# A change to a kernel

A Trainium2 kernel in raw Bass. Each change is traced through the code before it is run; then its result is given, and at the end why.

## The inputs

From the reference program:

~~~python
D_MODEL = 1024
BATCH = 1
SEQ = 512
DEPTH = 2
N_MIXERS = 2
D_FF = 4 * D_MODEL
NORM_EPS = 1e-6
GLA_HEADS = 4
GLA_DK = D_MODEL // 2 // GLA_HEADS
GLA_DV = D_MODEL // GLA_HEADS
GLA_GATE_RANK = 16
GLA_TAU = 16.0
GLA_CHUNK = 64
GLA_IN = 2 * GLA_HEADS * GLA_DK + 2 * D_MODEL + GLA_GATE_RANK
DIFF_HEADS = 8
DIFF_DH = D_MODEL // DIFF_HEADS // 2
DIFF_DV = 2 * DIFF_DH
DIFF_IN = 3 * D_MODEL
ROPE_THETA = 500000.0
ROPE_DIM = DIFF_DH // 4
Q_BLOCK = 128
N_GLA = (DEPTH + 1) // 2
N_DIFF = DEPTH // 2
DEPTH_2 = 1
CHUNK = 64
A_HEADS = 4
A_HEAD_DIM = 128
A_WIDTH = A_HEADS * A_HEAD_DIM
A_KV_RANK = 128
IDX_HEADS = 8
IDX_DIM = 64
TOPK_MAX = 256
B_HEADS = 4
B_KEY_DIM = 128
B_VAL_DIM = 128
B_WIDTH = B_HEADS * B_VAL_DIM
B_FORGET = B_HEADS * B_KEY_DIM
D_MIX = A_WIDTH + B_WIDTH
REL_BUCKETS = 32
REL_MAX_DIST = 256
DEEPNORM_ALPHA = (2.0 * DEPTH_2) ** 0.25
DEEPNORM_BETA = (8.0 * DEPTH_2) ** -0.25
LN_EPS = 1e-5
RMS_EPS = 1e-6
_drawn_inputs = setup_inputs
def setup_inputs(seed=0):
    out = dict(first_inputs(seed))
    for name, value in second_inputs(seed + 1).items():
        if name != "x":
            out[name + "_2"] = value
    return out
def setup_inputs(seed=0):
    import zlib
    import numpy as np
    out = dict(_drawn_inputs(seed))
    spreads = {}
    factors = {'gla_b_a': 4.622,
     'gla_b_r': 8.0,
     'gla_norm_g': 5.562,
     'diff_subln_g': 5.791,
     'w_uk_2': 3.377,
     'kv_norm_g_2': 8.0,
     'rel_bias_2': 8.0,
     'lb_logits_2': 5.344,
     'hgrn_norm_g_2': 5.994,
     'ln_b_2': 2.869}
    for name, (base, spread) in spreads.items():
        noise = np.random.default_rng([zlib.crc32(name.encode()), seed]).standard_normal(out[name].shape)
        drawn = base * np.exp(spread * noise) if base else spread * noise
        out[name] = __import__('jax').numpy.asarray(drawn.astype(out[name].dtype))
    for name, factor in factors.items():
        out[name] = (out[name] * factor).astype(out[name].dtype)
    return out
~~~

## The kernel

This version passes the check below. Parts that the changes do not touch are left out, as marked.

~~~python
import math
from contextlib import ExitStack
import numpy as np
import concourse.bass as bass
# ... lines 5 to 11 stand in the diff
ACT = mybir.ActivationFunctionType
AX = mybir.AxisListType
P = 128
T = 512
# ... lines 16 to 30 left out
CON = {"ident": (0, 128), "tri": (128, 128), "scan": (256, 512), "lev": (768, 7 * 128),
       "rot": (1664, 128), "adm": (1792, 128), "cau": (1920, 128), "freq": (2048, 1), "ropem": (2049, 1)}
NCON = 2050
# ... lines 34 to 47 left out
        self.new, self.sems, self.count, self.table, self.engine, self.order = new, {}, {}, {}, "", 0
# ... lines 49 to 51 left out
        self.engine, self.order = engine, 0
# ... lines 53 to 56 left out
    def done(self, name, *key):
        stage = self.STAGES.get(name.split("_")[0])
        of = f"{stage}_{self.engine}" if stage else name
        self.order += 1
        return self.count_up(of, name, key, 1, self.engine, self.order)
# ... lines 62 to 68 left out
    def at(self, name, *key):
        return (name, key) + self.table.get((name, key), ("", 0, "", 0))
# ... lines 71 to 76 left out
    def wait_ge(self, *events):
        if not self.real:
            return
        for name, key, of, value, engine, order in events:
            assert value > 0, (name, key)
            if value <= self.value.get(of, 0) or engine and order <= self.order.get(engine, 0):
                continue
            self.op.wait_ge(self.sig.sem(of), value)
            self.value[of] = value
            if engine:
                self.order[engine] = order
class Ring:
# ... lines 89 to 92 left out
    def take(self, key, *ends):
        i = self.n % len(self.bufs)
        self.n += 1
        self.place[key] = i
        before, self.ends[i] = self.ends.get(i, self.first), ends
        return self.bufs[i], [self.sig.at(*e) for e in before]
# ... lines 99 to 102 left out
FIRST = 7
BANKS = {0: 0, 1: 2, 2: 3, 3: 4, 4: 5, 5: 6, 6: 1}
def slot_of(b):
    return b if b < FIRST else b % 3
def before(b):
    return {FIRST: 1, FIRST + 1: 2, FIRST + 2: 0}.get(b, b - 3) if b >= FIRST else None
def bank_before(b):
    return {FIRST: 6, FIRST + 1: 0}.get(b, b - 2) if b >= FIRST else None
# ... lines 111 to 119 left out
for _h in range(4):
    _n = 1 + 6 * _h
    _first = [6, 6, 8, 8, 7, 6, 6] if _h == 0 else [_n, _n + 1, _n + 2, _n + 3, _n + 3, _n + 4, _n + 5]
    GLA_TASKS += [(_first[0], "v", (_h, 0), 1), (_first[1], "v", (_h, 1), 1), (_first[2], "ks", _h, 1)]
    GLA_TASKS += [(_first[3], "head", _h, 4)] + ([(_first[4], "gates", _h + 1, 1)] if 0 < _h < 3 else [])
    GLA_TASKS += [(_first[5], "r", (_h, 0), 1), (_first[6], "r", (_h, 1), 1)]
# ... lines 126 to 132 stand in the diff
                  "q": [(_n, "q", _h, 1)], "i": [(_n, "i", _h, 1), (_n, "rec", _h, 9)], "qa": [(_n, "qa", _h, 1)],
                  "ga": [(_n, "ga", _h, 1)], "gb": [(_n, "gb", _h, 1), (_n, "gate", _h, 3)]}[_kind]
    TWO_TASKS += [(_n, "att", _n - 23, 7)] if 23 <= _n < 27 else []
ADA_AT = {}
for _b in list(range(FIRST, GLA_WO + 6)) + list(range(MLP0, MLP0 + 64)):
# ... lines 138 to 140 left out
def top_rounds():
    left, out = {}, {}
    for n in range(6, 28):
        for i, slot in ((1, 6), (2, 8), (3, 10)):
            if n == slot:
# ... lines 146 to 153 left out
def build(nc, D, out):
    ctx = ExitStack()
    with ctx:
        sig = Signals(lambda n: ctx.enter_context(nc.semaphore(n)))
        at, done, landed = sig.at, sig.done, sig.landed
        def sb(name, shape, dt=F, c=ctx):
            return c.enter_context(nc.sbuf_tensor("sb_" + name, shape, dt))
        X = sb("X", [P, 8, T])
        Hh, Hl = sb("Hh", [P, 8, T], R), sb("Hl", [P, 8, T], R)
        Oh, Ol = sb("Oh", [P, 8, T], R), sb("Ol", [P, 8, T], R)
        Wh, Wl = sb("Wh", [P, 3, 8, 128], R), sb("Wl", [P, 3, 8, 128], R)
        RAW = sb("RAW", [P, 3, 1024])
# ... lines 166 to 173 stand in the diff
        epsb = sb("epsb", [P, 2])
        CB = sb("CB", [P, 1024])
        relb = sb("relb", [32, 4])
# ... lines 177 to 181 left out
        PS = ctx.enter_context(nc.psum_tensor("PS", [P, 8, T], F))
        ada_ctx, gla_ctx, diff_ctx = ExitStack(), ExitStack(), ExitStack()
        ARW = sb("ARW", [P, 3, 1024], c=ada_ctx)
        with gla_ctx:
            qd, ki, ksT, sct = (sb(n, [P, 2, T], c=gla_ctx) for n in ("qd", "ki", "ksT", "sct"))
            gvT, rg = sb("vT", [P, 2, 4, 256], c=gla_ctx), sb("rg", [P, 2, 2, T], c=gla_ctx)
            GS = sb("S", [P, 7, 256], c=gla_ctx)
# ... lines 189 to 192 left out
        with diff_ctx:
            dvT = sb("dvT", [P, 3, 4, 128], c=diff_ctx)
            RC, RSn = sb("ropec", [P, T], c=diff_ctx), sb("ropes", [P, T], c=diff_ctx)
            QK = sb("QK", [P, 2, 2, T], c=diff_ctx)
            WK = sb("WK", [P, 14, T], c=diff_ctx)
            dst = sb("st", [P, 8, 8], c=diff_ctx)
# ... lines 199 to 203 left out
        WL = [Wl[:, n] for n in range(3)] + [OV(Ol, n) for n in range(4)]
        CPS = PS[:, 0:2, :].rearrange("p a t -> p (a t)")
# ... lines 206 to 216 left out
        FB = sb("FB", [P, 6, T])
# ... lines 218 to 222 left out
        scr = nc.dram_tensor("scr", (4, 128, 640), F, kind="Internal").ap()
        bank = lambda b: PS[:, BANKS.get(b, b % 2), :]
        ada_buf = lambda s: s % 11 if s < 16 else (s - 16) % 3
# ... lines 226 to 231 stand in the diff
        TB = Ring(sig, [PS[:, i, :] for i in (2, 3)], ("evac_a", 1), ("evac_a", 2))
        G45 = Ring(sig, [PS[:, i, :] for i in (4, 5)], ("evac_d", 3), ("evac_d", 4))
        G456 = Ring(sig, [PS[:, i, :] for i in (4, 5, 6)])
        TA = Ring(sig, [TMA[:, i, :] for i in range(5)])
        TD = Ring(sig, [TMD[:, i, :] for i in range(2)], ("cact",))
        TP = Ring(sig, [TMD[:, i, :] for i in range(2)], ("c_t",))
        LAT, LSQ = TMD[:, 0, :], TMD[:, 1, :]
        WA = Ring(sig, [WK[:, i, :] for i in range(11)])
# ... lines 240 to 242 left out
        PB = Ring(sig, [x[:, h, :] for h in range(3) for x in (SH, vT)])
# ... lines 244 to 246 left out
        rings = (IX, SG, TB, G45, G456, TA, TD, TP, WA, WP, WD, FR, PB, PT)
        V = lambda n, j=0, k=1: vec[:, VEC[n][0] + j:VEC[n][0] + j + k]
        C = lambda n: con[:, CON[n][0]:CON[n][0] + CON[n][1]]
        ident = C("ident")
# ... lines 251 to 266 left out
        PLAN = [(D["w_a"], 16)]
# ... lines 268 to 281 left out
        def sync_program(e):
            def weights(b):
                if b >= BLOCKS:
                    return
                src, m = PLAN[b]
                if b >= FIRST:
                    e.wait_ge(at("w_lo", before(b)))
                e.op.dma_start(RAWS[slot_of(b)][:, 0:8 * m], src).then_inc(*landed(f"raw{slot_of(b)}", b))
# ... lines 290 to 293 left out
            def slot(b):
                weights(b + 3)
                if b in ADA_AT:
                    ada(ADA_AT[b])
            def bias_table(h):
                ap = scr[h]
                skew = bass.AP(tensor=ap.tensor, offset=ap.offset + 127, ap=[[639, 128], [1, 512]])
                e.op.dma_start(TBIAS[h], skew).then_inc(*landed(f"bias{h}", h))
# ... lines 302 to 364 left out
        def pe_program(e):
            mm = e.op.matmul
# ... lines 367 to 370 left out
            def add_k(b, k, rhs, first, last):
# ... lines 372 to 376 left out
                ins = mm(to[0:m, :], WL[si][:, k, 0:m], hi[:, k, :], start=False, stop=last)
# ... lines 378 to 383 left out
            def turned(to, src, n=4):
                for i in range(n):
                    ins = e.op.transpose(to[:, i * 128:(i + 1) * 128], src[:, i * 128:(i + 1) * 128], ident)
# ... lines 387 to 403 left out
            for n in range(2):
                ins = mm(PS[:, n, :], ones[0:1, :], CB[0:1, n * T:(n + 1) * T], start=True, stop=True)
# ... lines 406 to 427 left out
            def gla_scores(h):
# ... lines 429 to 431 left out
                for t in range(4):
                    ts = slice(t * 128, (t + 1) * 128)
                    ins = mm(to[:, ts], ki[:, b, ts], qd[:, b, ts], start=True, stop=True)
                ins.then_inc(*done("g_sc", h))
            def gla_states(h, n0):
# ... lines 437 to 440 left out
                for par in range(2):
                    e.wait_ge(*free[par])
                    lo = 64 * par
                    for n in [n for n in ns if n % 2 == par]:
                        w = (n - n0) // 2 * 256
                        ins = mm(to[par][:, w:w + 256], four(ksT[:, b, :])[lo:lo + 64, n // 2, :],
                                 gvT[:, b][lo:lo + 64, n // 2, :], start=True, stop=True)
                    ins.then_inc(*done("g_kv", h, n0, par))
            def gla_out(h):
# ... lines 450 to 455 left out
                for v in range(2):
                    vs = slice(v * 128, (v + 1) * 128)
                    for t in range(4):
                        to = PS[:, 6 + v, t * 128:(t + 1) * 128]
                        mm(to, gvT[:, b, t, vs], sct[:, b, t * 128:(t + 1) * 128], start=True, stop=False)
                        for n in (2 * t, 2 * t + 1):
                            if n > 0:
                                u = 64 * (n % 2)
                                ins = mm(to[:, u:u + 64], GS[:, n - 1, vs], qd[:, b, n * 64:(n + 1) * 64],
                                         start=False, stop=n % 2 == 1)
                ins.then_inc(*done("g_o", h))
            def gla_tick(n):
                for kind, a, step in due(GLA_TASKS, n):
                    if kind == "v":
                        to, free = TB.take(("gv",) + a, ("g_v",) + a)
                        e.wait_ge(at("evac_a", GLA + 6 * a[0] + a[1]), at("con"), *free)
# ... lines 472 to 508 left out
            def mlp(first, i, tick):
# ... lines 510 to 516 left out
                for g in range(4):
# ... lines 518 to 521 left out
                    for d in range(8):
# ... lines 523 to 526 left out
                                e.wait_ge(at("o_lo", first + 16 * g, k))
                                add_k(b, k, (Oh, Ol), k == 0, k == 7)
                        else:
                            project(b, (Oh, Ol))
# ... lines 531 to 559 stand in the diff
                turned(to, WA.buf(("p1", h, i)), i + 1).then_inc(*done("d_pt", h, i))
            def diff_weigh(h, i):
                e.wait_ge(at("d_pT", h, i), at("d_v", h))
                if h:
                    e.wait_ge(at("d_on", h - 1))
                for s in range(i + 1):
                    ins = mm(PS[:, 7, i * 128:(i + 1) * 128], dvT[:, h % 3, s, :],
                             WA.buf(("pT", h, i))[:, s * 128:(s + 1) * 128], start=s == 0, stop=s == i)
                ins.then_inc(*done("d_o", h, i))
            def diff_tick(n):
                for kind, a, step in due(DIFF_TASKS, n):
                    if kind == "rope":
                        h, j = a
                        to, free = TB.take(("rot",) + a, ("d_q3",) + a)
                        e.wait_ge(at("evac_a", DIFF + 3 * h + j), *free)
                        mm(to, C("rot"), WA.buf(("q",) + a), start=True, stop=True).then_inc(*done("d_rot", *a))
                    elif kind == "v":
                        to, free = TB.take(("dv", a), ("d_v", a))
# ... lines 578 to 599 stand in the diff
            for b in (DIFF, DIFF + 1):
                open_block(b)
            for k in range(8):
                e.wait_ge(at("h_lo", 2, k))
# ... lines 604 to 613 left out
            def rel_bias(b):
# ... lines 615 to 617 left out
                for h in range(4):
                    mm(PS[:, 4 + h, :], rb[:, h, :], hot[:, 0:512], start=True, stop=True)
                to, free = TB.take("rel", ("rel_copy", 4))
                e.wait_ge(*free)
                for h in range(4):
                    ins = mm(to[:, h * 128:(h + 1) * 128], rb[:, h, :], hot[:, 512:640], start=True, stop=True)
                ins.then_inc(*done("rel_pe"))
            mlp(MLP1, 3, rel_bias)
            stat(4)
            def index_scores(i, heads):
                L = 128 * (i + 1)
# ... lines 629 to 634 left out
            def index_step(step):
                if step == 1:
                    to, free = TB.take("iw", ("iwt",))
                    e.wait_ge(at("evac_a", TWO + 4), *free)
                    for i in range(4):
                        ins = e.op.transpose(to[:, i * 8:(i + 1) * 8], FB[64:72, 1, i * 128:(i + 1) * 128],
                                             ident[64:72, 64:72])
                    ins.then_inc(*done("iw"))
                index_scores((step + 1) // 2, range(0, 4) if step % 2 else range(4, 8))
            def level(h, lv):
# ... lines 645 to 651 left out
                for t in range(4):
                    ts = slice(t * 128, (t + 1) * 128)
                    ins = mm(to[:, ts], left[:, ts], right[:, ts], start=True, stop=True)
                ins.then_inc(*done("r_lev", h, lv))
            def rec_step(h, step):
# ... lines 657 to 670 left out
                elif step == 7:
                    to, free = zip(*(G456.take(("rst", h, par), ("r_copy", h, par)) for par in range(2)))
                    e.wait_ge(at("r_ks", h), at("i_v", h))
                    for par in range(2):
                        e.wait_ge(*free[par])
                        lo = 64 * par
                        for n in [n for n in range(7) if n % 2 == par]:
                            ins = mm(to[par][:, n // 2 * 128:(n // 2 + 1) * 128],
                                     four(TA.buf(("b2", h)))[lo:lo + 64, n // 2, :],
                                     four(vT[:, h, :])[lo:lo + 64, n // 2, :], start=True, stop=True)
                        ins.then_inc(*done("r_kv", h, par))
                elif step == 8:
# ... lines 683 to 685 left out
                    for t in range(4):
                        to = PS[:, 7, t * 128:(t + 1) * 128]
                        mm(to, four(vT[:, h, :])[:, t, :], SH[:, h, t * 128:(t + 1) * 128], start=True, stop=False)
                        for n in (2 * t, 2 * t + 1):
                            if n > 0:
# ... lines 691 to 695 left out
                                ins = mm(to[:, u:u + 64], S2[:, n - 1, :], Q[:, h, n * 64:(n + 1) * 64],
# ... lines 697 to 700 left out
            def att_logits(h, *blocks):
                for i in blocks:
                    L = 128 * (i + 1)
# ... lines 704 to 711 left out
            def att_weigh(h, i):
# ... lines 713 to 717 left out
                for s in range(i + 1):
                    ins = mm(PS[:, 7, i * 128:(i + 1) * 128], ctok[:, s, :],
# ... lines 720 to 787 left out
        def act_program(e):
            act = e.op.activation
            def w_hi(b):
                if b >= BLOCKS:
                    return
                m = block_size(b)
                si = slot_of(b)
                e.wait_ge(at(f"raw{si}", b))
                if b >= FIRST:
                    e.wait_ge(at("proj", before(b)))
                act(WH[si][:, :, 0:m], RAWS[si][:, 0:8 * m].rearrange("p (k m) -> p k m", k=8),
                    ACT.Copy).then_inc(*done("w_hi", b))
# ... lines 800 to 810 left out
            def rstd(i, eps=0):
                src = STAT(i) if i < 5 else TB.buf("var")
# ... lines 813 to 821 left out
            def h_tile(i, j):
                A, Bc_, layer, which = AB[i]
                src = TD.buf(("xn", i, j))
                if i:
                    e.wait_ge(at("scm", layer, which), at("mod", layer, 24 * which + j))
                else:
                    e.wait_ge(at("mod", 0, j))
                    act(A[:, j:j + 1], MOD[:, 0, 8 + j:9 + j], ACT.Identity, scale=V("n00", j),
                        bias=V("n00", j)).then_inc(*done("sca", j))
# ... lines 831 to 865 left out
            act(cs, CPS, ACT.Exp, scale=-1.0).then_inc(*done("c_exp"))
# ... lines 867 to 871 left out
            act(cs, cs, ACT.Exp, scale=-1.0).then_inc(*done("c_inv"))
# ... lines 873 to 881 left out
            def gates_first(h):
                a1, free = TA.take(("ga1", h), ("g_en", h), ("g_td", h))
                e.wait_ge(at("z", h), *free)
                act(a1, Z(h), ACT.Abs, bias=V("b_a", h)).then_inc(*done("g_abs", h))
                e.wait_ge(at("g_abs", h))
                act(a1, a1, ACT.Exp, scale=-1.0).then_inc(*done("g_e", h))
                e.wait_ge(at("g_e", h))
                act(a1, a1, ACT.Ln, bias=1.0).then_inc(*done("g_ln", h))
            def gates_then(h):
                a1, a2 = TA.buf(("ga1", h)), TD.buf(("ga2", h))
                EB, EN, EK = (EX[:, h % 2, i, :] for i in range(3))
                e.wait_ge(at("g_scan", h))
                if h > 1:
                    e.wait_ge(at("evac_d", GLA + 6 * (h - 2) + 3), at("g_dec", h - 2))
                act(EB, a1, ACT.Exp, scale=1.0 / 16).then_inc(*done("g_eb", h))
                act(EN, a1, ACT.Exp, scale=-1.0 / 16).then_inc(*done("g_en", h))
                e.wait_ge(at("g_td", h))
                act(EK, a2, ACT.Exp, scale=-1.0 / 16).then_inc(*done("g_ek", h))
# ... lines 900 to 902 left out
            def gla_tick(n):
                for kind, a, step in due(GLA_TASKS, n):
# ... lines 905 to 918 left out
                    elif kind == "head" and step == 3:
                        for v in range(2):
                            to, free = TA.take(("gs", a, v), *([("g_y", a, 1)] if v == 0 else [("o_lo", GLA_WO, 2 * a)]))
                            e.wait_ge(at("g_o", a), *free)
                            act(to, PS[:, 6 + v, :], ACT.Square).then_inc(*done("g_sq", a, v))
# ... lines 924 to 927 left out
            def gla_evac(b):
# ... lines 929 to 931 left out
                elif j > 3:
# ... lines 933 to 935 left out
                    act(rg[:, h % 2, v, :], bank(b), ACT.Identity, bias=V("b_r", 2 * h + v)).then_inc(*done("evac_a", b))
# ... lines 937 to 939 left out
            w_hi(FIRST)
# ... lines 941 to 943 left out
            w_hi(FIRST + 1)
            gates_then(0)
            gla_evac(5)
            w_hi(FIRST + 2)
            for b in range(FIRST, GLA_WO):
                gla_evac(b)
# ... lines 950 to 959 stand in the diff
                e.wait_ge(at("evac_d", GLA_WO + j))
                square(1, j)
                w_hi(GLA_WO + j + 3)
# ... lines 963 to 971 left out
            def angles(step):
# ... lines 973 to 979 left out
                elif step == 5:
                    e.wait_ge(at("lam_sum"))
                    act(lam2[:, 2:4], lam2[:, 0:2], ACT.Exp).then_inc(*done("lam_exp"))
            def rel_copies(step):
                if step <= 5:
# ... lines 985 to 987 left out
                    act(to, PS[:, 4 + h, :] if h < 4 else TB.buf("rel"), ACT.Copy).then_inc(*done("rel_copy", h))
                elif step == 7:
                    e.wait_ge(at("lb_d"))
                    act(lb2[:, 1:3, :], lb2[:, 1:3, :], ACT.Exp).then_inc(*done("lb_exp"))
            def mlp(first, i, extra):
# ... lines 993 to 995 left out
                for g in range(4):
                    for c in range(8):
# ... lines 998 to 1001 left out
                        w_hi(b + 3)
                    for d in range(8):
# ... lines 1004 to 1006 left out
                            square(i + 1, d)
                        w_hi(b + 3)
            mlp(MLP0, 1, angles)
# ... lines 1010 to 1024 stand in the diff
                act(to[:, 0:128 * (i + 1)], TB.buf(("dp", h, i))[:, 0:128 * (i + 1)],
                    ACT.Copy).then_inc(*done("d_pT", h, i))
            def diff_tick(n):
                for kind, a, step in due(DIFF_TASKS, n):
                    if kind == "v":
                        e.wait_ge(at("d_vt", a))
                        if a > 2:
                            e.wait_ge(at("d_o", a - 3, 1))
# ... lines 1033 to 1057 stand in the diff
                h, j = divmod(n, 3)
                if j < 2:
                    to, free = WA.take(("q", h, j), ("d_rot", h, j), ("d_q2", h, j))
# ... lines 1061 to 1065 left out
                w_hi(DIFF + n + 3)
            for n in range(24, 32):
                diff_tick(n)
            for j in range(8):
                e.wait_ge(at("evac_d", DIFF_WO + j))
                square(3, j)
                w_hi(DIFF_WO + j + 3)
# ... lines 1073 to 1077 left out
            def index_relu(i, heads):
                L = 128 * (i + 1)
                for e8 in heads:
                    to, free = IX.take(("ix", i, e8), ("ix_add", i, e8))
                    e.wait_ge(at("ix", i, e8), *free)
                    act(to[:, 0:L], G456.buf(("ix", i, e8))[:, 0:L], ACT.Relu,
                        scale=0.125).then_inc(*done("ix_relu", i, e8))
            def decayed(h, *lvs):
                for lv in lvs:
                    two = FR.buf(("F", h, lv)).rearrange("p (n a c) -> p n a c", a=2, c=LEVELS[lv])
                    e.wait_ge(at("r_f", h, lv))
                    act(two[:, :, 0], two[:, :, 0], ACT.Exp, scale=-1.0).then_inc(*done("r_el", h, lv))
                    act(two[:, :, 1], two[:, :, 1], ACT.Exp).then_inc(*done("r_er", h, lv))
            def rec_step(h, step):
# ... lines 1092 to 1097 left out
                elif step == 5:
                    b1 = TP.buf(("b1", h))
                    e.wait_ge(at("r_tl", h))
                    act(b1, b1, ACT.Exp, scale=-1.0).then_inc(*done("r_eb", h))
                    act(Bc[:, h, :], Bc[:, h, :], ACT.Exp).then_inc(*done("r_ebh", h))
# ... lines 1103 to 1117 left out
                elif step == 8:
                    on, free = TA.take(("ron", h), ("r_ob", h))
                    e.wait_ge(at("r_o", h), *free)
                    act(on, PS[:, 7, :], ACT.Copy).then_inc(*done("r_on", h))
# ... lines 1122 to 1126 left out
            def att_softmax(h, *blocks):
                for i in blocks:
                    L, p = 128 * (i + 1), PB.buf(("p", h, i))
                    sl = st[:, 4 * h + i, :]
                    e.wait_ge(at("a_max", h, i))
                    act(p[:, 0:L], p[:, 0:L], ACT.Exp, bias=sl[:, 0:1], accum_out=sl[:, 1:2]).then_inc(*done("a_exp", h, i))
                for i in blocks:
                    L, p = 128 * (i + 1), PB.buf(("p", h, i))
                    e.wait_ge(at("a_rec", h, i))
                    act(p[:, 0:L], p[:, 0:L], ACT.Copy, scale=st[:, 4 * h + i, 2:3]).then_inc(*done("a_p", h, i))
# ... lines 1137 to 1157 left out
            def two_tick(n):
                for kind, a, step in due(TWO_TASKS, n):
# ... lines 1160 to 1166 left out
                    elif kind == "f":
# ... lines 1168 to 1171 left out
                        act(to, TA.buf(("f", a)), ACT.Ln, scale=oml[:, a:a + 1],
                            bias=lb[:, a:a + 1]).then_inc(*done("f_ln", a))
# ... lines 1174 to 1232 left out
            for j in range(8):
                e.wait_ge(at("yg", j))
                act(X[:, j, :], X[:, j, :], ACT.Identity, bias=V("ln_b", j)).then_inc(*done("y", j))
        def dve_program(e):
            tt, ts, stt = e.op.tensor_tensor, e.op.tensor_scalar, e.op.scalar_tensor_tensor
            def w_lo(b):
# ... lines 1239 to 1241 left out
                e.wait_ge(at("w_hi", b))
# ... lines 1243 to 1256 left out
            def slot(b):
                w_lo(b + 3)
                if b in ADA_AT:
                    ada(ADA_AT[b])
# ... lines 1261 to 1277 left out
            def residual(first, b, j):
                layer, t = gate_mod[first]
                e.wait_ge(at("proj", b), at("mod", layer, t + j))
                stt(X[:, j, :], bank(b), gates_of[first][:, j:j + 1], X[:, j, :], ALU.mult,
                    ALU.add).then_inc(*done("evac_d", b))
            def o_lo(stage, k, src, before=None):
                e.wait_ge(at("o_hi", stage, k))
                tt(Ol[:, k, :], src, Oh[:, k, :].bitcast(F), ALU.subtract).then_inc(*done("o_lo", stage, k))
            def one_more(b, key):
                s = TA.buf(key)
                e.wait_ge(at("s_exp", b))
                ts(s, s, 1e18, 1.0, ALU.min, ALU.add).then_inc(*done("s_one", b))
# ... lines 1290 to 1292 left out
            ts(cs, cs, 1e18, 1.0, ALU.min, ALU.add).then_inc(*done("c_one"))
# ... lines 1294 to 1307 left out
            for j in range(8):
# ... lines 1309 to 1311 left out
                if j < 6:
                    x_norm(0, j + 2)
                if j < 5:
# ... lines 1315 to 1323 stand in the diff
                ts(a2, Z(h), V("b_a", h), 0.0, ALU.add, ALU.min).then_inc(*done("g_min", h))
            def gates_then(h):
                a1, a2 = TA.buf(("ga1", h)), TD.buf(("ga2", h))
                e.wait_ge(at("g_min", h), at("g_ln", h))
                tt(a2, a2, a1, ALU.subtract).then_inc(*done("g_log", h))
                e.wait_ge(at("g_log", h), at("con"))
                e.op.tensor_tensor_scan(a1, C("scan"), a2, 0.0, ALU.mult, ALU.add).then_inc(*done("g_scan", h))
                e.wait_ge(at("g_scan", h))
                tt(chunks(a2), chunks(a1), chunks(a1)[:, :, 63:64].to_broadcast([P, 8, 64]),
                   ALU.subtract).then_inc(*done("g_td", h))
                e.wait_ge(at("g_eb", h))
                e.op.tensor_copy(gdec[:, h, :], chunks(EX[:, h % 2, 0, :])[:, :, 63]).then_inc(*done("g_dec", h))
            def gla_states(h, n0):
                for n in range(n0, min(n0 + 4, 7)):
                    src = G45.buf(("gst", h, n0, n % 2))[:, (n - n0) // 2 * 256:((n - n0) // 2 + 1) * 256]
                    e.wait_ge(at("g_kv", h, n0, n % 2))
                    if n == 0:
                        if h:
                            e.wait_ge(at("g_o", h - 1))
                        e.op.tensor_copy(GS[:, 0, :], src).then_inc(*done("g_state", h, 0))
                    else:
                        e.wait_ge(at("g_state", h, n - 1), at("g_dec", h))
                        stt(GS[:, n, :], GS[:, n - 1, :], gdec[:, h, n:n + 1], src, ALU.mult,
                            ALU.add).then_inc(*done("g_state", h, n))
            def gla_norm(h):
# ... lines 1349 to 1352 left out
                for v in range(2):
                    stt(on[v], PS[:, 6 + v, :], V("gla_g", v), s1, ALU.mult, ALU.mult).then_inc(*done("g_x", h, v))
# ... lines 1355 to 1359 left out
            def gla_tick(n):
                for kind, a, step in due(GLA_TASKS, n):
# ... lines 1362 to 1371 left out
                    elif kind == "gates":
                        gates_then(a)
# ... lines 1374 to 1396 left out
            w_lo(FIRST)
            gates_first(0)
            w_lo(FIRST + 1)
            gates_then(0)
            w_lo(FIRST + 2)
# ... lines 1402 to 1415 stand in the diff
                residual(GLA_WO, GLA_WO + j, j)
                slot(GLA_WO + j)
            def hidden(first, g, c):
# ... lines 1419 to 1426 left out
            def angles(step):
                ang, nn = WK[:, 0, :], WK[:, 1, :]
                if step == 1:
# ... lines 1430 to 1432 left out
                    ts(ang, ang, C("freq"), None, ALU.mult).then_inc(*done("ang_mid", 1))
                    e.wait_ge(at("ang_mid", 1))
                    ts(nn, ang, 1.0 / TWO_PI, 12582912.0, ALU.mult, ALU.add).then_inc(*done("ang_mid", 2))
                    e.wait_ge(at("ang_mid", 2))
                    ts(nn, nn, -12582912.0, None, ALU.add).then_inc(*done("ang_mid", 3))
                elif step == 2:
                    for n, c in enumerate((C1, C2, C3)):
                        e.wait_ge(at("ang_mid", 3 + n))
                        stt(ang, nn, -c, ang, ALU.mult, ALU.add).then_inc(*done("ang_mid", 4 + n))
                elif step == 3:
# ... lines 1443 to 1447 left out
                    ts(nn, nn, -1.0, math.pi / 2, ALU.mult, ALU.add).then_inc(*done("ang2"))
# ... lines 1449 to 1454 left out
                elif step == 5:
# ... lines 1456 to 1458 left out
                    ts(nlam, lam2[:, 4:5], -LAMBDA_INIT, None, ALU.add).then_inc(*done("nlam"))
                    ts(subg, V("sub_g"), 1.0 - LAMBDA_INIT, None, ALU.mult).then_inc(*done("subg"))
            def lower_bounds(step):
                if step == 6:
# ... lines 1463 to 1468 left out
                    ts(MK[0], C("adm"), NEG, None, ALU.max).then_inc(*done("mask", 0))
                elif step == 7:
                    e.wait_ge(at("lb_exp"))
                    tt(lb2[:, 3, :], lb2[:, 1, :], lb2[:, 2, :], ALU.add).then_inc(*done("lb_mid", 1))
# ... lines 1473 to 1477 left out
                    ts(oml, lb, -1.0, 1.0, ALU.mult, ALU.add)
                    ts(noml, lb, 1.0, None, ALU.subtract).then_inc(*done("lb_n"))
            def mlp(first, i, extra):
                norm(i)
                for g in range(4):
                    for c in range(8):
# ... lines 1484 to 1487 left out
                        slot(b)
                    for d in range(8):
                        b = first + 16 * g + 8 + d
                        residual(first, b, d)
                        slot(b)
# ... lines 1493 to 1501 stand in the diff
                p0, p1 = WA.buf(("p0", h, i)), WA.buf(("p1", h, i))
                e.wait_ge(at("d_exp", h, i, 1), at("nlam"))
                e.op.reciprocal(sl[:, 4:6], sl[:, 2:4]).then_inc(*done("d_rec", h, i))
                e.wait_ge(at("d_rec", h, i))
                tt(sl[:, 6:7], sl[:, 5:6], nlam, ALU.mult).then_inc(*done("d_nl", h, i))
# ... lines 1507 to 1515 stand in the diff
                        h, j = a
                        q3, free = WD.take(("q3",) + a, ("d_rope",) + a)
                        e.wait_ge(at("d_rot", *a), at("sin"), *free)
                        tt(q3, TB.buf(("rot",) + a), RSn[:], ALU.mult).then_inc(*done("d_q3", *a))
                        e.wait_ge(at("d_q3", *a), at("d_q2", *a))
                        if h > 1:
                            e.wait_ge(at("d_sc", h - 2, 1))
# ... lines 1523 to 1534 stand in the diff
                        e.wait_ge(at("d_y", a))
                        o_lo(DIFF_WO, a, on)
            for n in range(24):
# ... lines 1538 to 1542 left out
            e.op.tensor_copy(rb[:], relb[:].unsqueeze(2).to_broadcast([32, 4, 128])).then_inc(*done("rel_rep"))
            for j in range(8):
                residual(DIFF_WO, DIFF_WO + j, j)
                slot(DIFF_WO + j)
# ... lines 1547 to 1555 left out
            def index_add(i, heads):
                L = 128 * (i + 1)
                for e8 in heads:
                    b1 = IX.buf(("ix", i, e8))
                    e.wait_ge(at("ix_relu", i, e8), at("iwt"))
                    if e8 == 0:
                        ts(sel[i], b1[:, 0:L], iwt[:, i, 0:1], 0.0, ALU.mult, ALU.add).then_inc(*done("ix_add", i, 0))
                    else:
                        e.wait_ge(at("ix_add", i, e8 - 1))
                        stt(sel[i], b1[:, 0:L], iwt[:, i, e8:e8 + 1], sel[i], ALU.mult,
                            ALU.add).then_inc(*done("ix_add", i, e8))
                    if e8 == 7:
                        e.wait_ge(at("ix_add", i, 7))
                        tt(sel[i][:, L - 128:L], sel[i][:, L - 128:L], C("adm"), ALU.add).then_inc(*done("top", i, -1))
            def top(i, r):
# ... lines 1571 to 1574 left out
                if r == 15:
                    e.wait_ge(at("top", i, r))
                    ts(MK[i], sel[i], -3.3e38, -1.0, ALU.is_le, ALU.add).then_inc(*done("mask_1", i))
# ... lines 1578 to 1614 left out
            def att_logits(h, *blocks):
                for i in blocks:
                    L = 128 * (i + 1)
# ... lines 1618 to 1621 left out
            def att_softmax(h, *blocks):
                for i in blocks:
                    L, p = 128 * (i + 1), PB.buf(("p", h, i))
                    e.wait_ge(at("a_msk", h, i))
                    e.op.reduce_max(st[:, 4 * h + i, 0:1], p[:, 0:L], axis=AX.X, negate=True).then_inc(*done("a_max", h, i))
                for i in blocks:
                    sl = st[:, 4 * h + i, :]
# ... lines 1629 to 1703 left out
        def pool_program(e):
# ... lines 1705 to 1776 left out
            def att_mask(h, *blocks):
                for i in blocks:
                    L, p = 128 * (i + 1), PB.buf(("p", h, i))
# ... lines 1780 to 1805 left out
def shape_constants():
    con = np.zeros((P, NCON), np.float32)
# ... lines 1808 to 1838 left out
def layout(i):
    col = lambda v: np.ascontiguousarray(v).reshape(-1, P).T
    a = {k: np.asarray(v) for k, v in i.items()}
    con, hot = shape_constants()
# ... lines 1843 to 1884 left out
~~~

## The check

Each version is built for the chip and then run in the instruction-level simulator with its race detector on. The run must end, and the outputs must be finite and agree with the reference within bounds. A version can fail by a data race, a semaphore race, a deadlock, NaN or inf, wrong values, a read of memory that it has not written, or a refusal by the build. The simulator fills memory that was never written with NaN and refuses most reads of bytes that still belong to an earlier tile.

## Change 1, to the kernel above

~~~diff
--- before.py
+++ after.py
@@ -5,7 +5,6 @@
 from concourse import mybir
 F = mybir.dt.float32
 R = mybir.dt.float32r
-B16 = mybir.dt.bfloat16
 I32 = mybir.dt.int32
 U32 = mybir.dt.uint32
 ALU = mybir.AluOpType
@@ -126,7 +125,7 @@
 DIFF_TASKS = []
 for _h in range(8):
     _n = 3 * _h
-    DIFF_TASKS += [(_n, "rope", (_h, 0), 1), (_n + 1, "rope", (_h, 1), 1), (_n + 2, "v", _h, 1), (_n + 2, "att", _h, 7)]
+    DIFF_TASKS += [(_n, "rope", (_h, 0), 1), (_n + 1, "rope", (_h, 1), 1), (_n + 2, "v", _h, 1), (_n + 2, "att", _h, 6)]
 TWO_TASKS = []
 for _n, (_kind, _h) in enumerate(ORDER_2):
     TWO_TASKS += {"iq": [], "ik": [(_n, "index", 0, 6)], "c": [(_n, "c", 0, 2)], "f": [(_n, "f", _h, 1)],
@@ -166,8 +165,6 @@
         vec = sb("vec", [P, NVEC])
         con = sb("con", [P, NCON])
         ones = sb("ones", [P, 128])
-        identb = sb("identb", [P, 128], B16)
-        caub = sb("caub", [P, 128], B16)
         MOD = sb("MOD", [P, 2, 48])
         SC = sb("SC", [P, 4, 8])
         nbr = sb("nbr", [P, 8])
@@ -226,6 +223,7 @@
         ada_before = lambda s: s - 11 if s < 16 else 11 + s - 16 if s < 19 else s - 3
         STAT = lambda i: PS[:, 7, :] if i == 0 else TB.buf(("stat", i))
         Z = lambda h: PS[:, 7, :] if h == 0 else TB.buf(("z", h))
+        SCORES = lambda i: {3: PS[:, 4:6, :], 2: PS[:, 5:7, 0:384], 1: PS[:, 4:7:2, 0:256], 0: PS[:, 5:7, 384:512]}[i]
         on_pool = lambda i, j: i > 0 and j in (2, 4, 6)
         hot = CB[0:32, 0:640]
         S2 = CB[:, 0:896].rearrange("p (n v) -> p n v", v=128)
@@ -531,29 +529,21 @@
                         tick(b)
             mlp(MLP0, 1, lambda b: None)
             stat(2)
-            def diff_wide(h, i):
-                L, b = 128 * (i + 1), h % 2
-                e.wait_ge(at("d_rope", h, 0), at("d_rope", h, 1), at("caub"))
-                before = (h, 3) if i == 2 else (h - 1, 2) if h else None
-                if before:
-                    e.wait_ge(at("d_exp", *before, 1))
-                for m in range(2):
-                    r, to = slice(64 * m, 64 * m + 64), PS[:, 4 + m, 0:L]
-                    mm(to, QK[r, b, 0, i * 128:(i + 1) * 128], QK[r, b, 1, 0:L], start=True, stop=False)
-                    ins = mm(to[:, L - 128:L], identb[:], caub[:], start=False, stop=True)
-                ins.then_inc(*done("d_sc", h, i))
-            def diff_narrow(h, i):
-                L, b = 128 * (i + 1), h % 2
-                before = (h, 0) if i == 1 else (h - 1, 1) if h else None
-                if before:
-                    e.wait_ge(at("d_exp", *before, 1))
-                for m in range(2):
-                    r, to = slice(64 * m, 64 * m + 64), PS[:, 6, 256 * m:256 * m + L]
-                    mm(to, QK[r, b, 0, i * 128:(i + 1) * 128], QK[r, b, 1, 0:L], start=True, stop=False)
-                    ins = mm(to[:, L - 128:L], identb[:], caub[:], start=False, stop=True)
-                    ins.then_inc(*done("d_sc", h, i, m) if m == 0 else done("d_sc", h, i))
-                    if m == 0:
-                        e.wait_ge(at("d_sc", h, i, 0))
+            def diff_scores(h, *blocks):
+                e.wait_ge(at("d_rope", h, 0), at("d_rope", h, 1))
+                for i in blocks:
+                    L, b = 128 * (i + 1), h % 2
+                    if i == 3 and h:
+                        e.wait_ge(at("d_exp", h - 1, 1, 1), at("d_exp", h - 1, 0, 1))
+                    elif i == 2:
+                        e.wait_ge(at("d_exp", h, 3, 1), *([at("d_exp", h - 1, 1, 1)] if h else []))
+                    elif i == 1:
+                        e.wait_ge(at("d_exp", h, 0, 1))
+                    for m in range(2):
+                        r = slice(64 * m, 64 * m + 64)
+                        ins = mm(SCORES(i)[:, m, :], QK[r, b, 0, i * 128:(i + 1) * 128], QK[r, b, 1, 0:L], start=True,
+                                 stop=True)
+                    ins.then_inc(*done("d_sc", h, i))
             def diff_turn(h, i):
                 to, free = TB.take(("dp", h, i), ("d_pT", h, i))
                 e.wait_ge(at("d_p", h, i), *free)
@@ -578,22 +568,20 @@
                         e.wait_ge(at("evac_a", DIFF + 3 * a + 2), *free)
                         turned(to, TA.buf(("dv", a))).then_inc(*done("d_vt", a))
                     elif step == 1:
-                        diff_wide(a, 3)
-                        diff_narrow(a, 0)
+                        diff_scores(a, 3)
                     elif step == 2:
+                        diff_turn(a, 3)
+                        diff_scores(a, 2, 0)
+                    elif step == 3:
+                        diff_turn(a, 2)
                         diff_turn(a, 0)
-                        diff_wide(a, 2)
-                    elif step == 3:
-                        diff_turn(a, 3)
-                        diff_narrow(a, 1)
+                        diff_scores(a, 1)
                     elif step == 4:
-                        diff_turn(a, 2)
+                        diff_weigh(a, 3)
+                        diff_turn(a, 1)
                         diff_weigh(a, 0)
-                        diff_weigh(a, 3)
                     elif step == 5:
-                        diff_turn(a, 1)
                         diff_weigh(a, 2)
-                    elif step == 6:
                         diff_weigh(a, 1)
                     else:
                         sum_over_rows(("d", a), WA.buf(("sq", a)), at("d_sq", a), ("d_rs", a))
@@ -950,10 +938,11 @@
                 if b in (10, 16):
                     gates_first(b // 6 + 1)
                 gla_tick(b)
-                w_hi(b + 3)
                 if b == FIRST + 1:
                     gates_first(1)
+                elif b == FIRST + 2:
                     gates_then(1)
+                w_hi(b + 3)
             for n in range(6):
                 gla_tick(GLA_WO + n)
             for j in range(8):
@@ -1010,15 +999,15 @@
             rstd(2)
             for j in range(8):
                 h_tile(2, j)
-            def diff_exp(h, i):
-                L, sl = 128 * (i + 1), dst[:, (h * 4 + i) % 8, :]
-                e.wait_ge(at("d_max", h, i))
-                for m in range(2):
-                    to, free = WA.take((f"p{m}", h, i), ("d_p", h, i) if m == 0 else ("d_pt", h, i))
-                    src = PS[:, 4 + m, 0:L] if i > 1 else PS[:, 6, 256 * m:256 * m + L]
-                    e.wait_ge(*free)
-                    act(to[:, 0:L], src, ACT.Exp, bias=sl[:, m:m + 1],
-                        accum_out=sl[:, 2 + m:3 + m]).then_inc(*done("d_exp", h, i, m))
+            def diff_exp(h, *blocks):
+                for i in blocks:
+                    L, sl = 128 * (i + 1), dst[:, (h * 4 + i) % 8, :]
+                    e.wait_ge(at("d_max", h, i))
+                    for m in range(2):
+                        to, free = WA.take((f"p{m}", h, i), ("d_p", h, i) if m == 0 else ("d_pt", h, i))
+                        e.wait_ge(*free)
+                        act(to[:, 0:L], SCORES(i)[:, m, :], ACT.Exp, bias=sl[:, m:m + 1],
+                            accum_out=sl[:, 2 + m:3 + m]).then_inc(*done("d_exp", h, i, m))
             def diff_copy(h, i):
                 to, free = WA.take(("pT", h, i), ("d_o", h, i))
                 e.wait_ge(at("d_pt", h, i), *free)
@@ -1033,25 +1022,23 @@
                         act(dvT[:, a % 3], four(TB.buf(("dv", a))), ACT.Copy).then_inc(*done("d_v", a))
                     elif kind == "att" and step == 1:
                         diff_exp(a, 3)
-                        diff_exp(a, 0)
                     elif kind == "att" and step == 2:
+                        diff_copy(a, 3)
+                        diff_exp(a, 2, 0)
+                    elif kind == "att" and step == 3:
+                        diff_copy(a, 2)
                         diff_copy(a, 0)
-                        diff_exp(a, 2)
-                    elif kind == "att" and step == 3:
-                        diff_copy(a, 3)
                         diff_exp(a, 1)
                     elif kind == "att" and step == 4:
-                        diff_copy(a, 2)
+                        diff_copy(a, 1)
                     elif kind == "att" and step == 5:
-                        diff_copy(a, 1)
-                    elif kind == "att" and step == 6:
                         sq, free_sq = WA.take(("sq", a), ("d_y", a))
                         on, free_on = WA.take(("on", a), ("o_lo", DIFF_WO, a))
                         e.wait_ge(at("d_o", a, 1), *free_on)
                         act(on, PS[:, 7, :], ACT.Copy).then_inc(*done("d_on", a))
                         e.wait_ge(at("d_on", a), *free_sq)
                         act(sq, on, ACT.Square).then_inc(*done("d_sq", a))
-                    elif kind == "att" and step == 7:
+                    elif kind == "att" and step == 6:
                         rows_rstd(("d", a), WA.buf(("sq", a)), 128, "d_rs", a)
                         o_hi(DIFF_WO, a, WA.buf(("on", a)), at("d_y", a))
             for n in range(24):
@@ -1315,9 +1302,6 @@
                     w_lo(j + 2)
                 if j < 6:
                     ada(2 * j + 5)
-            e.wait_ge(at("con"))
-            e.op.tensor_copy(identb[:], ident)
-            e.op.tensor_copy(caub[:], C("cau")).then_inc(*done("caub"))
             def gates_first(h):
                 a2, free = TD.take(("ga2", h), ("g_ek", h))
                 e.wait_ge(at("g_abs", h), *free)
@@ -1402,14 +1386,15 @@
             for b in (3, 4, 6, 5):
                 gla_evac(b)
             for b in range(FIRST, GLA_WO):
+                if b == FIRST + 2:
+                    gates_then(1)
                 gla_evac(b)
                 if b in (10, 16):
                     gates_first(b // 6 + 1)
                 gla_tick(b)
-                slot(b)
                 if b == FIRST + 1:
                     gates_first(1)
-                    gates_then(1)
+                slot(b)
             for n in range(6):
                 gla_tick(GLA_WO + n)
             for j in range(8):
@@ -1493,9 +1478,11 @@
             mlp(MLP0, 1, angles)
             norm(2)
             def diff_max(h, i):
-                L, sl = 128 * (i + 1), dst[:, (h * 4 + i) % 8, :]
-                src = PS[:, 4:6, 0:L] if i > 1 else PS[:, 6, :].rearrange("p (m l) -> p m l", m=2)[:, :, 0:L]
+                sl, src = dst[:, (h * 4 + i) % 8, :], SCORES(i)
+                last = src[:, :, 128 * i:128 * i + 128]
                 e.wait_ge(at("d_sc", h, i))
+                tt(last, last, C("cau").unsqueeze(1).to_broadcast([P, 2, 128]), ALU.add).then_inc(*done("d_cau", h, i))
+                e.wait_ge(at("d_cau", h, i))
                 e.op.tensor_reduce(sl[:, 0:2], src, AX.X, ALU.max, negate=True).then_inc(*done("d_max", h, i))
             def diff_combine(h, i):
                 L, sl = 128 * (i + 1), dst[:, (h * 4 + i) % 8, :]
@@ -1507,9 +1494,11 @@
                 ts(p0[:, 0:L], p0[:, 0:L], sl[:, 4:5], None, ALU.mult).then_inc(*done("d_p0", h, i))
                 e.wait_ge(at("d_p0", h, i))
                 stt(p1[:, 0:L], p1[:, 0:L], sl[:, 6:7], p0[:, 0:L], ALU.mult, ALU.add).then_inc(*done("d_p", h, i))
-            def diff_scores(h, i):
-                diff_max(h, i)
-                diff_combine(h, i)
+            def diff_scores(h, *blocks):
+                for i in blocks:
+                    diff_max(h, i)
+                for i in blocks:
+                    diff_combine(h, i)
             def diff_tick(n):
                 for kind, a, step in due(DIFF_TASKS, n):
                     if kind == "rope":
@@ -1523,12 +1512,11 @@
                         tt(QK[:, h % 2, j, :], WP.buf(("q2",) + a), q3, ALU.add).then_inc(*done("d_rope", *a))
                     elif kind == "att" and step == 1:
                         diff_scores(a, 3)
-                        diff_scores(a, 0)
                     elif kind == "att" and step == 2:
-                        diff_scores(a, 2)
+                        diff_scores(a, 2, 0)
                     elif kind == "att" and step == 3:
                         diff_scores(a, 1)
-                    elif kind == "att" and step == 7:
+                    elif kind == "att" and step == 6:
                         on = WA.buf(("on", a))
                         e.wait_ge(at("d_rs", a), at("subg"))
                         stt(on, on, subg, WA.buf(("sq", a)), ALU.mult, ALU.mult).then_inc(*done("d_y", a))
~~~

### Trace

1. The hunks, in the diff's order.
- `B16` is removed, with the tiles `identb` and `caub`.
- The `"att"` task of each head goes from 7 steps to 6.
- `SCORES(i)` is new. Block 3 gets banks 4 and 5; block 2 gets banks 5 and 6, columns 0:384; block 1 gets banks 4 and 6, columns 0:256; block 0 gets banks 5 and 6, columns 384:512.
- PE: `diff_wide` and `diff_narrow` become `diff_scores`. The mask matmuls go, and the turn/weigh order changes.
- ACT and DVE: `gates_then(1)` moves from b = 8 to b = 9, and `w_hi`/`slot` calls shift.
- ACT: `diff_exp` takes several blocks and reads `SCORES(i)`. The copy steps move.
- DVE: the `caub` fill goes; `diff_max` adds the mask in PSUM under a new event `d_cau`; `diff_scores` runs all maxima before the combines.

2. Do any removed names keep a reader? `identb` and `caub` stood in the removed matmuls, and `at("caub")` stood in `diff_wide`, also removed. The event `("d_sc", h, i, 0)` is gone with its own wait. Among the printed lines, nothing is left hanging.

3. Are the new operands legal? For i = 3, `last` is `src[:, :, 384:512]`, shape [128, 2, 128] in banks 4 and 5. For i = 1, `4:7:2` gives banks 4 and 6, and `last` is columns 128:256. For i = 0, the view is 128 wide and `last` is all of it. The add has one PSUM tensor input, with `C("cau")` in SBUF as the other, and writes fp32. The Trainium skill's PSUM page allows VectorE one PSUM tensor input and 4-byte writes. The reader of the sum waits on `d_cau`, so the same-engine read-after-write is closed. `con` is awaited earlier on DVE by `gates_then(0)` with `at("con")`.

4. Does the accumulate state matter? Each score matmul is now single, `start=True, stop=True`. Block 0 clears the written bits of banks 5 and 6 after block 2 wrote there, but clearing leaves data alone, and no later matmul adds to block 2. The values survive.

5. Do m = 0 and m = 1 meet in one bank? They use row tiles 0 and 64. Block 3: banks 4/5. Block 2: banks 5/6, so bank 5 changes row tile from 64 to 0, after the wait `at("d_exp", h, 3, 1)`. Block 0 uses 5/6 with the same row tiles as block 2. Block 1 uses 4/6, row 0 in bank 4 and row 64 in bank 6, as before. No two unordered writes from different row tiles share a bank.

6. Ring `WA`, 11 slots, for a middle head on ACT. Numbering the takes from block 3: 0,1 p(3); 2 pT3; 3,4 p(2); 5,6 p(0); 7 q; 8 pT2; 9 pT0; 10,11 p(1); 12 q; 13 pT1; 14,15 next head's p(3); 16,17 sq,on; 18 next pT3; 19 next p0(2).
- Take 11 needs `d_p(h,3)`, made by the DVE combine at step 1.
- Take 13 needs `d_o(h,3)`. PE step 4 runs `diff_weigh(a, 3)` before `diff_turn(a, 1)`, so the copy of block 1 does not wait on work behind itself.
- Take 19 needs `d_o(h,2)`, from PE step 5, listed before the next head's step 2 in the same tick.
No cycle shows here.

7. Task length: head 7 starts at n = 23 and step 6 falls at n = 29, inside `range(24, 32)`. PE's `else` now catches step 6, matching ACT and DVE `step == 6`. Bank 7 is written in the order 3, 0, 2, 1, and ACT waits `d_o(a, 1)`, the last on PE's in-order queue. That closes.

8. Gates of head 1. On DVE `gates_then(1)` precedes `gla_evac(9)` and waits `at("g_eb", 1)`. ACT issues that only after its own `gla_evac(9)` and `gla_tick(9)`. Could ACT's tick 9 wait on DVE's block 9 work? At n = 9 the tasks are `"ks"` 0, `"head"` 0 step 1 and `"v"` (1, 1). ACT's lines for these are left out, so a cycle can neither be shown nor ruled out; it earns no verdict.

9. WAR between heads. Block 3 of head h waits for `d_exp(h-1, 1, 1)` and `d_exp(h-1, 0, 1)`. Block 2 waits for `d_exp(h, 3, 1)`. Block 1 waits for `d_exp(h, 0, 1)`, and ACT runs 2 then 0, so block 2's exponentials are read out too. At byte level every overwrite is ordered.

10. Now step 2 inside one head, h = 0, at bank level. PE runs `diff_scores(0, 2, 0)`:
- block 2: m = 0 to bank 5 columns 0:384, m = 1 to bank 6 columns 0:384, then the increment for `d_sc(0, 2)`;
- block 0: none of the three branches has `i == 0`, so no wait; m = 0 to bank 5 columns 384:512, m = 1 to bank 6 columns 384:512, then `d_sc(0, 0)`.
DVE runs `diff_max(0, 2)`, which waits only `at("d_sc", h, i)` with i = 2. It then reads and writes banks 5 and 6, columns 256:384, and reduces columns 0:384. Does anything hold PE's block 0 matmuls away from these accesses? PE does not wait for `d_max(0, 2)`, and DVE does not wait for `d_sc(0, 0)` until the next `diff_max`. Both touch all four quadrants of banks 5 and 6. The columns differ, but the PSUM page says that an address elsewhere in the same bank and quadrant still collides, a TensorE write against a VectorE read or write included. The pair is unordered.

11. A second pair follows. `diff_scores(h, *blocks)` on DVE runs `diff_max(h, 2)` and then `diff_max(h, 0)`. ACT's `diff_exp(h, 2, 0)` starts block 2 after `d_max(h, 2)`, reading banks 5 and 6, while DVE's add and reduce of block 0 work on the same banks at columns 384:512. DVE's block 0 waits only for `d_sc(h, 0)`, not for `d_exp(h, 2, 1)`. ScalarE against VectorE in one bank and quadrant is the same fault. It recurs in all 8 heads.

12. Did the old text separate these? Old block 2 lived in banks 4 and 5 and old block 0 in bank 6, each overwrite following an exp wait. The sharing of banks 5 and 6 is new, introduced by `2: PS[:, 5:7, 0:384]` beside `0: PS[:, 5:7, 384:512]`.

13. Weighing. Masking, values, rings and step counts hold where printed. The order in step 8 rests on unseen lines and stays a lesser risk of deadlock. The strongest finding is the PE/DVE pair on banks 5 and 6, followed by the DVE/ACT pair; no wait closes either. The bytes are disjoint, so the numbers would agree if only bytes were compared, and that is the remaining way to pass. The forecast is a PSUM bank conflict reported as a data race.

Verdict before the run: it fails with a data race (chance of passing: 33 in 100).

### Result

The version failed with a data race.

~~~text
PsumBankConflict: PSUM bank conflict (core 0): DVE READ(PS) and the earlier PE WRITE(PS) both use PSUM bank 5, partitions 0-31, and nothing orders them: the earlier instruction is PE instruction #2711 and engine DVE is only synchronized with PE instructions through #2710.
Prior Instruction I-3748 :  PE Matmult out=[dt.float32@PS_set+2944:[[4096, 128], [1, 128]]] in=[dt.float32@sb_QK_set+512:[[2048, 64], [1, 128]], dt.float32@sb_QK_set:[[2048, 64], [1, 128]]] start_tensor_calc=True stop_tensor_calc=True tile_size=(64, 128) tile_position=(0, 0) 
Current Instruction I-11179 : DVE TensorTensor wait:S[diff_pe]>=6 out=[dt.float32@PS_set+2816:[[4096, 128], [512, 2], [1, 128]]] in=[dt.float32@PS_set+2816:[[4096, 128], [512, 2], [1, 128]], dt.float32@sb_con_set+1920:[[2050, 128], [0, 2], [1, 128]]] op=AluOpType.add  update:S[diff_dve]++1
~~~

## Trying a fix

Step 10 found it. PE #2711, the m = 0 matmul at `PS_set+2944` (bank 5, column 384), is block 0's; the DVE add at +2816 (column 256) is block 2's mask, awaiting only `diff_pe` >= 6. Step 11's DVE/ACT pair must be closed too.

~~~diff
--- before.py
+++ after.py
@@ -540,4 +540,6 @@
                     elif i == 1:
                         e.wait_ge(at("d_exp", h, 0, 1))
+                    elif i == 0:
+                        e.wait_ge(at("d_exp", h, 2, 1))
                     for m in range(2):
                         r = slice(64 * m, 64 * m + 64)
~~~

Block 0's matmuls now follow `d_exp(h, 2, 1)`, hence block 2's add, reduce and exponentials. DVE's block 0 work waits `d_sc(h, 0)`, so it follows them too. The new wait falls inside one tick: ACT needs `d_pt(h, 3)`, already issued by PE, and DVE needs only `d_sc(h, 2)`, so no cycle shows. Left-out loop lines and faults hidden later in the run are the remaining risk; a pass is likely. Chance of passing: 85 in 100.

The patched version passed the check.

The pass confirms that the added branch closes the reported pair and brings no deadlock in the simulator; the patched version was not run on a chip. It cures the fault: block 0's matmuls follow `d_exp(h, 2, 1)`, and DVE's block 0 work follows `d_sc(h, 0)`, which also orders the second pair. It gives up the overlap of block 0's matmuls and maximum with block 2's maximum and exponentials; the bank layout stays.

## Why change 1 failed

The deciding rule comes from the message and from the Trainium skill's PSUM page: two engines may not use one bank and quadrant unordered, disjoint columns included.

Before the change, blocks 2 and 0 had no bank in common, and each overwrite of a scores bank followed an exponential wait, so a wait on the block's own `d_sc` was enough.

A chip would be harmed when the accesses overlap: the page gives `PSUM_COLLISION`, status 1004, wrong reads and mostly dropped writes. Not run on a chip.

The trace in hindsight. The forecast was right. Step 10 decided it.

Step 6 is false in "Numbering the takes from block 3: 0,1 p(3); 2 pT3" for "a middle head". The previous head's step 5 falls in the same tick as this head's step 2 and comes earlier in the task list, so its sq and on come before pT3. pT1 is then take 15, and the period is 16 takes, not 14. Apart from the place of the `q` takes, the printed order fits head 0 only. The place of the `q` takes within a tick rests on left-out lines.

Step 8 stayed open on left-out lines. The patched version keeps that gates order and ran to the end, which closes the deadlock doubt for the simulator.

Step 11's second pair is real by the code and was not the one reported. The patched version orders it.

To carry over. When a change places two score blocks in different columns of the same PSUM banks, check every pair of engines by bank and quadrant: the producer's next matmul against each reader, and each reader against the other.
